# A change to a kernel

A Trainium2 kernel in raw Bass. Each change is traced through the code before it is run; then its result is given, and at the end why.

## The inputs

From the reference program:

~~~python
D_MODEL = 1024
BATCH = 1
SEQ = 256
DEPTH = 2
N_A_LAYERS = (DEPTH + 1) // 2
N_B_LAYERS = DEPTH // 2
DIFF_HEAD_DIM = 64
DIFF_V_DIM = 2 * DIFF_HEAD_DIM
DIFF_HEADS = D_MODEL // DIFF_V_DIM
MOBA_HEAD_DIM = 64
MOBA_HEADS = D_MODEL // MOBA_HEAD_DIM
MOBA_BLOCK = 256
MOBA_TOPK = 3
D_FF = 4 * D_MODEL
REL_BUCKETS = 32
REL_MAX_DIST = 128
REL_HEADS = 2 * DIFF_HEADS
Q_BLOCK = 128
DEEPNORM_ALPHA = (2 * DEPTH) ** 0.25
DEEPNORM_BETA = (8 * DEPTH) ** -0.25
LN_EPS = 1e-5
DEPTH_2 = 1
EPS = 1e-6
NEG_INF = -1e30
FORCE_SCORE = 1e9
ROPE_THETA = 500000.0
A_HEADS = 8
A_KV_HEADS = 2
A_HEAD_DIM = 64
A_ROPE_DIM = A_HEAD_DIM // 4
CMP_LEN = 32
CMP_STRIDE = 16
CMP_HIDDEN = 256
SLC_LEN = 64
SLC_TOPK = 16
WINDOW = 512
A_WIDTH = A_HEADS * A_HEAD_DIM
A_KV_WIDTH = A_KV_HEADS * A_HEAD_DIM
B_HEADS = 8
Q_LORA = 256
KV_LORA = 128
B_NOPE = 64
B_ROPE = 32
B_V = 64
B_QK = B_NOPE + B_ROPE
B_WIDTH = B_HEADS * B_V
MIX_WIDTH = A_WIDTH + B_WIDTH
IN_WIDTH = sum(IN_SIZES)
P_HEADS = 8
def setup_inputs(seed=0):
    out = dict(first_inputs(seed))
    for name, value in second_inputs(seed + 1).items():
        if name != "x":
            out[name + "_2"] = value
    return out
def setup_inputs(seed=0):
    import zlib
    import numpy as np
    out = dict(_drawn_inputs(seed))
    spreads = {}
    factors = {'lam_a': 8.0,
     'subln_a': 8.0,
     'norm1_gain_2': 3.508,
     'nsa_q_gain_2': 8.0,
     'nsa_kc_gain_2': 8.0,
     'nsa_ks_gain_2': 8.0,
     'nsa_kw_gain_2': 8.0,
     'mla_q_lora_gain_2': 8.0,
     'mla_kv_lora_gain_2': 6.851,
     'mla_q_gain_2': 8.0,
     'mla_k_gain_2': 8.0,
     'out_gain_a_2': 5.706,
     'out_gain_b_2': 5.029,
     'norm2_gain_2': 8.0,
     'peer_w_q_2': 5.319,
     'peer_sub_keys_2': 5.234,
     'peer_u_2': 5.833,
     'peer_v_2': 5.228}
    for name, (base, spread) in spreads.items():
        noise = np.random.default_rng([zlib.crc32(name.encode()), seed]).standard_normal(out[name].shape)
        drawn = base * np.exp(spread * noise) if base else spread * noise
        out[name] = __import__('jax').numpy.asarray(drawn.astype(out[name].dtype))
    for name, factor in factors.items():
        out[name] = (out[name] * factor).astype(out[name].dtype)
    return out
~~~

## The kernel

This version passes the check below. Parts that the changes do not touch are left out, as marked.

~~~python
from contextlib import ExitStack, contextmanager
import math
import numpy as np
import concourse.bass as bass
from concourse import mybir
F32 = mybir.dt.float32
F32R = mybir.dt.float32r
U32 = mybir.dt.uint32
I32 = mybir.dt.int32
ALU = mybir.AluOpType
ACT = mybir.ActivationFunctionType
X = mybir.AxisListType.X
P = 128
D = 1024
S = 256
NT = S // P
NB = D // P
HALF = 512
HEADS = 16
HD = 64
# ... lines 21 to 54 left out
def shape_constants():
# ... lines 56 to 65 left out
    count = np.broadcast_to(np.arange(TOPK), (P, TOPK))
    return np.concatenate([np.eye(P), causal, cmp_mask.reshape(P, -1), row_seen, count],
                          axis=1).astype(np.float32)
CO_ID, CO_CAUSAL, CO_CMP, CO_SEEN, CO_COUNT, CO_END = np.cumsum(
    [0, P, 384, 2 * NT * 2 * N_CMP, NT, TOPK]).tolist()
LAST_GROUPS = (0, 4), (4, 8), (8, 10), (10, 12), (12, 14), (14, 15), (15, 16)
class Count:
    def __init__(self, engine):
        self.engine = engine
# ... lines 75 to 77 left out
    def take(self, name, n=1):
        self.skip(name, n)
        return self.seen[name] if self.trip is None else self.trip * self.per[name] + self.seen[name]
    @contextmanager
    def loop(self, trips, **per):
        before = dict(self.seen)
# ... lines 84 to 87 left out
        for name in self.seen:
            taken = self.seen[name] - before.get(name, 0)
            assert taken == per.get(name, 0), (name, taken)
# ... lines 91 to 96 stand in the diff
    with ExitStack() as ctx:
        sems = {}
        def sem(name):
            if name not in sems:
                sems[name] = ctx.enter_context(nc.semaphore(name))
            return sems[name]
# ... lines 103 to 112 left out
        with ExitStack() as over:
# ... lines 114 to 116 left out
            act_low = split("act_low", [P, 2, HALF])
            act_sq = split("act_sq", [P, 2, HALF], F32)
            split("pad_to_sco_end", [P, 7280 - 6144], F32)
            w_split.append([split("w1_high", [P, 2048]), split("w1_low", [P, 2048])])
            hT_low = split("hT_low", [P, NB, S])
            hT_high = split("hT_high", [P, NB, S])
            act_high = split("act_high", [P, 2, HALF])
        with ExitStack() as over:
            hT_low_qkv = split("hT_low_qkv", [P, NB, S])
# ... lines 126 to 134 left out
        with ExitStack() as over:
            split("pad_to_arena", [P, 30088], F32)
            split_u = split("split_u", [P, 8192])
            split_v = split("split_v", [P, 8192])
# ... lines 139 to 144 left out
        hT = sb("hT", [P, NB, S])
        act = sb("act", [P, 2, HALF])
        relu = sb("relu", [P, 2, HALF])
        wide_gain = sb("wide_gain", [P, 3, D])
        ring = sb("ring", [P, 4, 2048])
        qkT = sb("qkT", [P, 2, 2, S])
# ... lines 151 to 153 left out
        omap = sb("omap", [P, NT, P])
        arena_u = sb("arena_u", [P, 8, D])
        ln_gb = arena_u[:, :, :].rearrange("p (s g) d -> p s g d", g=2)
        arena_v = sb("arena_v", [P, 8, D])
        av = arena_v[:, :, :].rearrange("p r d -> p (r d)")
        bias = av[:, 0:HEADS * S].rearrange("p (m k) -> p m k", m=HEADS)
        tmp = av[:, HEADS * 384:HEADS * 384 + 2048].rearrange("p (t d) -> p t d", t=NT)
# ... lines 161 to 168 stand in the diff
            small_at[0] += n
            return small[:, small_at[0] - n:small_at[0]]
        lam_in, lam_prod = tmp[:, 1, 0:256], tmp[:, 1, 256:320]
# ... lines 172 to 197 left out
        au = arena_u[:, :, :].rearrange("p r d -> p (r d)")
# ... lines 199 to 206 left out
        mqT = qkring[0:QK, 0, :].rearrange("p (h s) -> p h s", s=S)
        mkT = qkring[0:QK, 1, :].rearrange("p (h s) -> p h s", s=S)
        ones, settled = piece(1), piece(1)
        gain1_turned, gain2_turned, query_eps = piece(8), piece(8), piece(2)
        def pieces_r(*at):
            return [part[:, a:a + D] for part, a in at]
        w_out_high = [pieces_r((split_u, 0), (split_u, 1024)), pieces_r((split_v, 2048), (split_v, 3072)), pieces_r((split_u, 2048), (split_u, 3072)),
                      [w_split[1][0][:, cc * D:cc * D + D] for cc in range(2)]]
        w_out_low = [pieces_r((split_u, 5120), (split_u, 6144)), pieces_r((split_v, 4096), (split_v, 5120)), pieces_r((split_u, 4096), (split_u, 7168)),
                     [w_split[1][1][:, cc * D:cc * D + D] for cc in range(2)]]
        final_high, final_low = pieces_r((split_u, 0), (split_u, D)), pieces_r((split_v, 4096), (split_v, 5120))
        w_in_pairs = [[part[:, :] for part in w_split[1]], [split_v[:, at:at + 2048] for at in (0, 2048)],
                      [part[:, :] for part in w_split[0]]]
        w_in_place = (0, 1, 2, 0, 1, 2, 1, 0)
        w_in_names = [("w1", "w2", "w0")[n] for n in w_in_place]
        v_main = [[x[:, :] for x in pair] for pair in v_split]
        v_early = [[w_split[1][part][:, at:at + D] for part in range(2)] for at in (0, D)]
        v_parts = [[(v_main + [pieces_r((split_v, at), (split_v, at + D)) for at in (0, 2048)])[c % 4] for c in range(NB)],
                   v_early + [[qk_split[0][1][:, :], v_split[1][1][:, :]], v_main[0], pieces_r((split_u, 0), (split_u, D)),
                              pieces_r((split_v, 4096), (split_v, 5120))] + v_main]
        slots = [ring[:, 0, :], ring[:, 1, :], ring[:, 3, :], uv_proj[:, :]]
        slots += [au[:, 2048 * r:2048 * r + 2048] for r in range(4)]
        slots += [av[:, 2048:4096], av[:, 4096:6144], uv_mk[:, 0, :], uv_mk[:, 1, :], uv_gain[:, 0, :], uv_gain[:, 1, :],
# ... lines 230 to 235 left out
        zeros = omap[:, 0, :]
# ... lines 237 to 244 left out
        def bit(n, dt=F32):
# ... lines 246 to 248 left out
            return part if dt is F32 else part.bitcast(dt)
# ... lines 250 to 254 left out
        ps = [ctx.enter_context(nc.psum_tensor(f"ps{i}", [P, HALF], F32)) for i in range(8)]
        def rows(w, j, n=2):
            return w[j * n * P:(j + 1) * n * P, :].rearrange("(c p) n -> p c n", p=P)
        def cols(w, at, n=256):
# ... lines 259 to 262 left out
        rel_rows = nc.dram_tensor("rel_rows", (HEADS * 384,), F32, kind="Internal").ap()
# ... lines 264 to 266 left out
        def _(sp):
# ... lines 268 to 274 left out
            def load(where, slot, name, dst, *srcs, landed=None):
                if used.get(name):
                    sp.wait_ge(sem(name + "_used"), count.take(name + "_used"))
                used[name] = True
                for n, src in enumerate(srcs):
                    sp.dma_start(dst(where[:, slot, :], n), src).then_inc(sem(landed or name + "_landed"), 16)
# ... lines 281 to 294 left out
            def qk_chunks(w):
                by_row = w.rearrange("f p n -> p f n")
                with count.loop(3, qk0_used=1, qk1_used=1) as i:
                    for b in range(2):
                        load(qkring, b, f"qk{b}", whole,
                             by_row[:, bass.ds(i * 2 + (2 + b), 1), :].rearrange("p f n -> p (f n)"))
# ... lines 301 to 310 left out
            def down_rows(down, j):
                return down.rearrange("(j c p) n -> p j c n", p=P, c=2)[:, bass.ds(j, 1), :, :].rearrange(
                    "p j c n -> p (j c) n")
            sp.dma_start(bucket_sb, T["buckets"]).then_inc(sem("bias_in_landed"), 16)
            sp.dma_start(relb_sb[0:32, :], T["rel_bias"]).then_inc(sem("bias_in_landed"), 16)
            for t in range(NT):
# ... lines 317 to 323 stand in the diff
            qk_chunks(T["qk_a"])
            mlp_chunks(0)
            value_chunks(T["v_b"])
            count.skip("mlp_done")
            sp.wait_ge(sem("qk0_used"), count.take("qk0_used"))
            qk_chunk(T["qk_b"], 0)
            qk_chunk(T["qk_b"], 1)
            nat_chunks(w_out_b, landed="raw")
            qk_chunks(T["qk_b"])
            mlp_chunks(1)
            for j in range(8):
                if j == 4:
                    sp.wait_ge(sem("mlp_done"), count.take("mlp_done"))
                    sp.dma_start(w_uq.rearrange("p (c n) -> p c n", c=2), T["mla_w_uq_2"][0].rearrange("(c p) n -> p c n", p=P))\
                        .then_inc(sem("qk0_landed"), 16)
                    sp.dma_start(w_ukv, T["mla_w_ukv_2"][0]).then_inc(sem("qk1_landed"), 16)
# ... lines 340 to 343 left out
            for n, w1 in enumerate((T["cmp_k_w1_2"][0], T["cmp_v_w1_2"][0])):
                for j in range(2):
                    chunk(as_blocks(256), w1[j * D:(j + 1) * D, :].rearrange("(c p) n -> p c n", p=P))
                if n == 0:
                    sp.wait_ge(sem("flow_x0_ready"), count.take("flow_x0_ready"))
# ... lines 349 to 357 left out
            sp.wait_ge(sem("attention_done"), count.take("attention_done"))
            sp.dma_start(keys, T["peer_sub_keys_2"][0].rearrange("h t n d -> n (h t) d")).then_inc(sem("pe_table_landed"), 16)
            for j in range(P_HEADS):
                load(ring, PEER_SLOT, f"ring{PEER_SLOT}", lambda s, i: s, T["peer_wq"][j])
            sp.wait_ge(sem("y_ready"), count.take("y_ready", 2))
            sp.dma_start(out[0, 0:P, :], h[:, 0, :]).then_inc(sem("stored"), 16)
            for k in range(2):
                half = slice(k * HALF, (k + 1) * HALF)
                sp.wait_ge(sem("y_ready"), count.take("y_ready"))
                sp.dma_start(out[0, P:S, half], h[:, 1, half]).then_inc(sem("stored"), 16)
            sp.wait_ge(sem("stored"), count.take("stored", 48))
        @block.tensor
        def _(pe):
# ... lines 371 to 379 left out
            def turn_over(src, ready=None, split=False):
                for t in range(NT):
                    if ready:
                        pe.wait_ge(sem(ready), count.take(ready))
                    for c in range(NB):
                        last = pe.transpose(ps[4 + c // 2][:, (c % 2) * S + t * P:(c % 2) * S + t * P + P],
                                            src[:, t, c * P:(c + 1) * P], ident)
                        if t == NT - 1 and c % 2:
                            last.then_inc(sem("turned_s" if split else "turned_v" if c < 4 else "turned_a"), 1)
# ... lines 389 to 401 stand in the diff
                    if c % 2 == 0:
                        pe.wait_ge(sem("hT_split"), count.take("hT_split"))
# ... lines 404 to 415 left out
            def value_product(layer, c, k):
                last = product(ps[k][:, :], [x[:, c, (k // 2) * P:(k // 2) * P + P] for x in (hT_high, hT_low_qkv)],
                               [x[:, (k % 2) * HALF:(k % 2 + 1) * HALF] for x in v_parts[layer][c]],
# ... lines 419 to 422 left out
            def turn_tile(src, t):
                pe.wait_ge(sem("h_ready"), count.take("h_ready"))
                for c in range(NB):
                    last = pe.transpose(ps[4 + 2 * t + c // 4][:, (c % 4) * P:(c % 4 + 1) * P], src[:, t, c * P:(c + 1) * P],
# ... lines 427 to 429 left out
            def values_by_tile():
                turn_tile(h, 0)
                pe.wait_ge(sem("hT_split"), count.take("hT_split"))
# ... lines 433 to 440 left out
                pe.wait_ge(sem("hT_split"), count.take("hT_split", 2))
# ... lines 442 to 446 left out
                pe.wait_ge(sem("hT_split"), count.take("hT_split"))
# ... lines 448 to 458 left out
            def scores(q, k, banks, rows_of=lambda m: slice(64 * m, 64 * m + 64)):
                for m in range(2):
                    pe.matmul(ps[banks[m]][:, 0:P], q(m)[:, 0:P], k(m)[:, 0:P], start=True, stop=True)
                for m in range(2):
                    pe.matmul(ps[banks[m]][:, P:384], q(m)[:, P:S], k(m)[:, 0:S], start=True, stop=True)\
# ... lines 464 to 470 left out
            def weigh(b, v, dv):
                for m in range(2):
                    pe.wait_ge(sem("probT_v" if m == 0 else "probT_a"), count.take("probT_v" if m == 0 else "probT_a"))
                    o = ps[6 + b]
                    at = 2 * m * dv
                    pe.matmul(o[:, at:at + dv], probT[:, m, 0:P], v(m, 0), start=True, stop=True)
                    pe.matmul(o[:, at + dv:at + 2 * dv], probT[:, m, P:2 * P], v(m, 0), start=True, stop=False)
                    last = pe.matmul(o[:, at + dv:at + 2 * dv], probT[:, m, 2 * P:3 * P], v(m, 1),
                                     start=False, stop=True)
                last.then_inc(sem("weighed"), 1)
            def attend_block(f, b, dv, more=True):
# ... lines 482 to 510 stand in the diff
                with count.loop(3, qk_split0=2, qk_split1=2, qkT_ready=4, probs_ready=8, probT_v=2, probT_a=2) as i:
                    for b in range(2):
                        attend_block(i * 2 + b, b, dv)
                attend_block(6, 0, dv)
                attend_block(7, 1, dv, more=False)
# ... lines 516 to 519 left out
            def product(dst, a, b, start, stop):
                pe.matmul(dst, a[0], b[0], start=start, stop=False, skip_group_check=True)
                pe.matmul(dst, a[0], b[1], start=False, stop=False, skip_group_check=True)
                return pe.matmul(dst, a[1], b[0], start=False, stop=stop, skip_group_check=True)
            def split_natural():
                for j in range(4):
                    slot = (turn[0] + j) % 4
                    pe.wait_ge(sem("hT_split"), count.take("hT_split"))
                    order = [(cc, k) for k in range(4) for cc in range(2)] if j == 3 else \
                            [(cc, k) for cc in range(2) for k in range(4)]
                    for n, (cc, k) in enumerate(order):
# ... lines 531 to 535 left out
                        cut = slice(cc * D + (k % 2) * HALF, cc * D + (k % 2 + 1) * HALF)
# ... lines 537 to 544 left out
            def up(b, first=False, pair=1):
                for fb in range(2):
                    for c in range(NB):
                        if first and fb == 0 and c % 2 == 0:
                            pe.wait_ge(sem("hT_split"), count.take("hT_split"))
# ... lines 550 to 696 left out
            def out_and_first_choice():
                pe.wait_ge(sem("hT_split"), count.take("hT_split"))
                pe.wait_ge(sem("w0_split"), count.take("w0_split", 4))
# ... lines 700 to 705 left out
                pe.wait_ge(sem("hT_split"), count.take("hT_split", 2))
                pe.wait_ge(sem("w0_split"), count.take("w0_split", 2))
# ... lines 708 to 714 left out
                pe.wait_ge(sem("pe_table_landed"), count.take("pe_table_landed", 16))
# ... lines 716 to 730 left out
                pe.wait_ge(sem("hT_split"), count.take("hT_split"))
# ... lines 732 to 766 left out
            def hybrid_attention():
# ... lines 768 to 781 left out
                pe.wait_ge(sem("hT_split"), count.take("hT_split"))
# ... lines 783 to 789 left out
                pe.wait_ge(sem("hT_split"), count.take("hT_split", 3))
# ... lines 791 to 914 left out
            pe.matmul(ps[0][0:HEADS, 0:384], relb_sb, bucket_sb, start=True, stop=True).then_inc(sem("bias_rows_ready"), 1)
# ... lines 916 to 918 left out
            attention_layer(P, first=True)
# ... lines 920 to 932 left out
        def _(sc):
            count = Count(sc)
            def take_turned():
                for c in range(2, 4):
                    sc.wait_ge(sem("turned_a"), count.take("turned_a"))
                    sc.activation(hT[:, 2 * c:2 * c + 2, :], ps[4 + c][:, :].rearrange("p (c s) -> p c s", c=2), ACT.Copy)\
                        .then_inc(sem("hT_a"), 1)
            def take_tile(t):
                for c in range(2, 4):
                    sc.wait_ge(sem("turned_a"), count.take("turned_a"))
# ... lines 943 to 953 stand in the diff
                    sc.wait_ge(sem(free), count.take(free))
                for half in range(2):
                    part = slice(half * D, min((half + 1) * D, width))
                    sc.activation(w_split[pair][0][:, part], ring[:, slot, part], ACT.Copy)\
                        .then_inc(sem("w_high"), 1)
            def take_tile_high(t):
                for n in range(2):
                    sc.wait_ge(sem("turned_s"), count.take("turned_s"))
                    sc.activation(hT_high[:, 4 * n:4 * n + 4, t * P:(t + 1) * P],
                                  ps[4 + 2 * t + n][:, :].rearrange("p (c s) -> p c s", c=4), ACT.Copy)\
                        .then_inc(sem("hT_high"), 1)
            def v_high(layer, c, free=None):
# ... lines 966 to 969 left out
                sc.activation(v_parts[layer][c][0], ring[:, c // 2, (c % 2) * D:(c % 2 + 1) * D], ACT.Copy)\
                    .then_inc(sem("w_high"), 1)
            def qk_high(b, part):
                if part == 0:
                    sc.wait_ge(sem(f"qk{b}_landed"), count.take(f"qk{b}_landed", 16))
                sc.activation(qk_split[part][0][:, :], qkring[:, b, part * D:(part + 1) * D], ACT.Copy)\
                    .then_inc(sem("w_high"), 1)
# ... lines 977 to 1007 left out
            def take_probT():
                sc.wait_ge(sem("probT_a_turned"), count.take("probT_a_turned"))
                sc.activation(probT[:, 1, :], ps[3][:, 0:384], ACT.Copy).then_inc(sem("probT_a"), 1)
# ... lines 1011 to 1025 left out
            def attention_layer(first=False):
                if first:
                    sc.wait_ge(sem("bias_rows_ready"), count.take("bias_rows_ready"))
                    sc.activation(bias_rows, ps[0][0:HEADS, 0:384], ACT.Copy).then_inc(sem("bias_rows_set"), 1)
                    v_high(0, 0)
                    take_turned_high()
# ... lines 1032 to 1048 left out
                for part in range(2):
                    qk_high(0, part)
                count.skip("acc_ready", 2)
# ... lines 1052 to 1062 stand in the diff
                qk_high(1, 1)
                with count.loop(3, sco_ready=8, proj_ready=4, probT_a_turned=2, qk0_landed=16, qk1_landed=16):
                    attend_block(0)
                    attend_block(1)
                attend_block(0, split=False)
                attend_block(1, more=False, split=False)
            def final_split():
# ... lines 1070 to 1079 stand in the diff
                count.skip("acc_ready", 4)
                layer_norm()
                take_turned_high()
                split_high(2, 1, "w1_used")
                def step(b, more=True, first=False):
                    if first:
                        split_high(2 * b + 1, 0, "up_ready")
                    elif more:
                        split_high(2 - 2 * b, 1, "up_ready")
                    else:
                        final_split()
                        sc.wait_ge(sem("up_ready"), count.take("up_ready"))
                    sc.activation(relu[:, b, :], ps[4 + b][:, :], ACT.Relu).then_inc(sem("relu_ready"), 1)
                    sc.wait_ge(sem("relu_ready"), count.take("relu_ready"))
                    sc.activation(act_high[:, b, :], relu[:, b, :], ACT.Square).then_inc(sem("act_high"), 1)
                    if more and not first:
                        split_high(2 * b + 1, 0, "w0_used")
                step(0, first=True)
                with count.loop(N_CHUNK // 2 - 1, up_ready=2, relu_ready=2, w0_used=2, raw0_landed=16, raw1_landed=16,
                                raw2_landed=16, raw3_landed=16):
                    step(1)
                    step(0)
                step(1, more=False)
                count.skip("acc_ready", 4)
# ... lines 1104 to 1115 left out
            def turned_high(n, bank):
                half, t = divmod(n, NT)
                sc.wait_ge(sem("turned_s"), count.take("turned_s"))
                sc.activation(hT_high[:, 4 * half:4 * half + 4, t * P:(t + 1) * P],
                              ps[bank][:, :].rearrange("p (c s) -> p c s", c=4), ACT.Copy).then_inc(sem("hT_high"), 1)
# ... lines 1121 to 1125 left out
            def out_and_first_choice():
# ... lines 1127 to 1133 left out
                sc.activation(keysT_first, ps[4][:, 0:2 * P], ACT.Copy).then_inc(sem("keysT_ready"), 1)
# ... lines 1135 to 1137 left out
                for n, bank in enumerate((4, 5, 0, 1)):
                    at = slice(2 * P + n * HALF, min(2 * P + (n + 1) * HALF, 2048))
                    sc.wait_ge(sem("keys_turned"), count.take("keys_turned"))
                    sc.activation(keysT[:, at], ps[bank][:, 0:at.stop - at.start], ACT.Copy).then_inc(sem("keysT_ready"), 1)
                square_sum(1)
                take_rows(1, 3)
                sc.activation(hT[:, :, 0:P], hT_first, ACT.Copy).then_inc(sem("keysT_ready"), 1)
# ... lines 1145 to 1192 left out
            def hybrid_attention():
# ... lines 1194 to 1213 left out
                sc.activation(loraT[:, 2, :], ps[2][:, 0:S], ACT.Copy).then_inc(sem("loraT_ready"), 1)
# ... lines 1215 to 1257 left out
                def take_low_rank(n, bank):
                    sc.wait_ge(sem("m_turned_a"), count.take("m_turned_a"))
                    sc.activation((mqT, mkT)[n % 2][:, 2 * (n // 2):2 * (n // 2) + 2, :],
                                  ps[bank][0:QK, :].rearrange("p (h s) -> p h s", h=2), ACT.Copy).then_inc(sem("mT_a"), 1)
# ... lines 1262 to 1265 left out
                sc.activation(c_probT, ps[7][:, :], ACT.Copy).then_inc(sem("c_probT_a"), 1)
# ... lines 1267 to 1278 left out
            attention_layer(first=True)
            def in_high(c, free=None):
                sc.wait_ge(sem(f"raw{c % 4}_landed"), count.take(f"raw{c % 4}_landed", 16))
                if free:
                    sc.wait_ge(sem(free), count.take(free))
# ... lines 1284 to 1290 stand in the diff
            sc.wait_ge(sem("small_landed"), count.take("small_landed", 16 * N_SMALL))
            in_high(0)
# ... lines 1293 to 1304 left out
        def _(po):
# ... lines 1306 to 1308 left out
            po.memset(neg_half, -0.5).then_inc(sem("pool_cleared"), 1)
            po.wait_ge(sem("pool_cleared"), count.take("pool_cleared"))
# ... lines 1311 to 1320 stand in the diff
                po.dma_start(ln_gb[:, s, 1, :], to_partitions(T[b][layer])).then_inc(sem("ln_landed"), 16)
            def power(dst, src, ready, done):
                po.wait_ge(sem(ready), count.take(ready))
                po.tensor_tensor(dst, src, neg_half[:, 0:src.shape[-1]] if len(src.shape) == 2 else neg_half, ALU.pow)\
# ... lines 1325 to 1336 left out
            loads = [(pos_i[:, 0:2], bass.AP(pos.tensor, 0, [[1, P], [P, NT]])),
                     (pos_i[0:15, 2:3], bass.AP(pos.tensor, 31, [[16, N_CMP], [1, 1]])),
                     (pos_i[15:30, 2:3], bass.AP(pos.tensor, 31, [[16, N_CMP], [1, 1]])),
# ... lines 1340 to 1344 left out
                     (cmp_posT[0:HD, :], bass.AP(T["cmp_pos_2"].tensor, 0, [[1, HD], [2 * HD, 16]])),
                     (cmp_posT[HD:P, :], bass.AP(T["cmp_pos_2"].tensor, HD, [[1, HD], [2 * HD, 16]])),
# ... lines 1347 to 1351 left out
            for dst, src in loads:
                po.dma_start(dst, src, allow_slow_non_contiguous=True).then_inc(sem("small_landed"), 16)
# ... lines 1354 to 1356 left out
            for dst, src in ((wide_gain[:, 1, 0:HALF], "out_gain_a_2"),
                             (wide_gain[:, 1, HALF:D], "out_gain_b_2"), (wide_gain[:, 2, :], "norm2_gain_2")):
                po.dma_start(dst, to_partitions(T[src][0])).then_inc(sem("gains_landed"), 16)
# ... lines 1360 to 1377 left out
            for part in halves:
                po.tensor_tensor(w_in_pairs[1][1][:, part], ring[:, 1, part], w_in_pairs[1][0][:, part].bitcast(F32),
                                 ALU.subtract).then_inc(sem("w2_split"), 1)
# ... lines 1381 to 1399 left out
            def rope(x):
# ... lines 1401 to 1407 left out
                po.tensor_tensor(x1, part[0], part[1], ALU.subtract).then_inc(sem("rope_step"), 1)
# ... lines 1409 to 1415 left out
            def split_out(j, slot, landed, between=lambda cc: None):
                po.wait_ge(sem(landed), count.take(landed, 16))
                for cc in range(2):
                    po.tensor_copy(w_out_high[j][cc], ring[:, slot, cc * D:(cc + 1) * D]).then_inc(sem("rope_step"), 1)
                    po.wait_ge(sem("rope_step"), count.take("rope_step"))
                    po.tensor_tensor(w_out_low[j][cc], ring[:, slot, cc * D:(cc + 1) * D], w_out_high[j][cc].bitcast(F32),
                                     ALU.subtract).then_inc(sem("rope_step"), 1)
                    po.wait_ge(sem("rope_step"), count.take("rope_step"))
                    po.sem_inc(sem("w0_split"), 1)
# ... lines 1425 to 1488 left out
        def _(ve):
# ... lines 1490 to 1498 left out
            def take_rows(t, bank):
                ve.wait_ge(sem("turned_v"), count.take("turned_v"))
# ... lines 1501 to 1512 stand in the diff
                    part = slice(half * D, min((half + 1) * D, width))
                    ve.tensor_tensor(w_split[pair][1][:, part], ring[:, slot, part],
                                     w_split[pair][0][:, part].bitcast(F32), ALU.subtract)\
                        .then_inc(sem(f"w{pair}_split"), 1)
            def take_tile_low(t, low=hT_low):
                for n in range(2):
                    ve.wait_ge(sem("hT_high"), count.take("hT_high"))
                    part = slice(4 * n, 4 * n + 4)
                    ve.tensor_tensor(low[:, part, t * P:(t + 1) * P], ps[4 + 2 * t + n][:, :].rearrange("p (c s) -> p c s", c=4),
                                     hT_high[:, part, t * P:(t + 1) * P].bitcast(F32), ALU.subtract).then_inc(sem("hT_split"), 1)
            def v_low(layer, c):
                ve.wait_ge(sem("w_high"), count.take("w_high"))
                high, low = v_parts[layer][c]
                ve.tensor_tensor(low, ring[:, c // 2, (c % 2) * D:(c % 2 + 1) * D], high.bitcast(F32), ALU.subtract)\
                    .then_inc(sem(f"w{c % 2}_split"), 1)
            def qk_low(b, part):
                ve.wait_ge(sem("w_high"), count.take("w_high"))
                ve.tensor_tensor(qk_split[part][1][:, :], qkring[:, b, part * D:(part + 1) * D],
                                 qk_split[part][0][:, :].bitcast(F32), ALU.subtract).then_inc(sem(f"qk_split{part}"), 1)
# ... lines 1532 to 1547 left out
            def differential(f, b, meanwhile=lambda: None):
# ... lines 1549 to 1581 left out
            def attend_block(f, b, finish, first=False, split=True):
                add_rel_bias(b, f)
                if first:
                    take_probT(b)
                else:
                    finish(f - 1, 1 - b, lambda: take_probT(b))
# ... lines 1588 to 1590 left out
            def attention_layer(finish):
                layer = 0 if finish is differential else 1
                v_low(layer, 0)
                if layer == 0:
                    take_turned_low(hT_low_qkv)
# ... lines 1596 to 1599 left out
                else:
                    v_low(1, 1)
                    layer_norm_by_tile(1, meanwhile=[lambda: take_tile_low(0, hT_low_qkv), lambda: v_low(1, 2)])
                    v_low(1, 3)
                    take_tile_low(1, hT_low_qkv)
                for c in range(4, NB):
                    v_low(layer, c)
                qk_low(0, 0)
                qk_low(0, 1)
                for k in range(2):
# ... lines 1610 to 1625 stand in the diff
            def add_out(t):
                for k in range(2):
                    ve.wait_ge(sem("acc_ready"), count.take("acc_ready"))
                    part = h[:, t, k * HALF:(k + 1) * HALF]
# ... lines 1630 to 1632 left out
            def residual(t, k):
                ve.wait_ge(sem("acc_ready"), count.take("acc_ready"))
                part = h[:, t, k * HALF:(k + 1) * HALF]
# ... lines 1636 to 1673 left out
                centre(s, 1)
                then(scale(s, 1))
                ve.sem_inc(sem("h_ready"), 1)
# ... lines 1677 to 1683 stand in the diff
                layer_norm(s)
                take_turned_low()
                split_low(2, 1)
                def step(b, more=True, first=False):
                    if first:
                        split_low(2 * b + 1, 0)
                    elif more:
                        split_low(2 - 2 * b, 1)
                    else:
                        for half in range(2):
                            ve.wait_ge(sem("w_high"), count.take("w_high"))
                            ve.tensor_tensor(final_low[half], ring[:, 3, half * D:(half + 1) * D], final_high[half].bitcast(F32),
                                             ALU.subtract).then_inc(sem("w1_split"), 1)
                    ve.wait_ge(sem("relu_ready"), count.take("relu_ready"))
                    then(ve.tensor_tensor(act_sq[:, b, :], relu[:, b, :], relu[:, b, :], ALU.mult))
                    ve.wait_ge(sem("act_high"), count.take("act_high"))
                    ve.tensor_tensor(act_low[:, b, :], act_sq[:, b, :], act_high[:, b, :].bitcast(F32), ALU.subtract)\
                        .then_inc(sem("act_ready"), 1)
                    if more and not first:
                        split_low(2 * b + 1, 0)
                step(0, first=True)
                with count.loop(N_CHUNK // 2 - 1, w_high=8, relu_ready=2, act_high=2, v_chain=2):
                    step(1)
                    step(0)
                step(1, more=False)
# ... lines 1709 to 1720 left out
            def in_low(c):
                high, low = w_in_pairs[w_in_place[c]]
                for a, z in ((0, D), (D, C_END)):
                    ve.wait_ge(sem("w_high"), count.take("w_high"))
# ... lines 1725 to 1753 left out
            def hybrid_attention():
# ... lines 1755 to 1853 left out
                ve.tensor_tensor(by_row, by_row, spread(c_peak, (1, 16), (0, 30)), ALU.subtract).then_inc(sem("c_sco_ready"), 1)
# ... lines 1855 to 1878 left out
                def finish(u, b, tiles=range(NT)):
# ... lines 1880 to 1882 left out
                    for m in range(2):
                        for t in tiles:
                            src = ps[6 + b][:, (2 * m + t) * HD:(2 * m + t + 1) * HD]
                            at = (0 if u < 8 else HALF) + (2 * f + m) * HD
                            dst = nat[:, t, at:at + HD]
# ... lines 1888 to 1911 left out
                def turned_low(n, bank):
                    half, t = divmod(n, NT)
                    part = (slice(4 * half, 4 * half + 4), slice(t * P, (t + 1) * P))
                    ve.wait_ge(sem("hT_high"), count.take("hT_high"))
                    ve.tensor_tensor(hT_low[:, part[0], part[1]], ps[bank][:, :].rearrange("p (c s) -> p c s", c=4),
                                     hT_high[:, part[0], part[1]].bitcast(F32), ALU.subtract).then_inc(sem("hT_split"), 1)
                def last_low(cc):
                    ve.wait_ge(sem("w_high"), count.take("w_high"))
                    ve.tensor_tensor(w_out_low[3][cc], ring[:, 1, cc * D:(cc + 1) * D], w_out_high[3][cc].bitcast(F32),
                                     ALU.subtract).then_inc(sem("w1_split"), 1)
# ... lines 1922 to 2207 left out
def kernel(**inputs):
# ... lines 2209 to 2211 left out
    arrays = {name: np.ascontiguousarray(value) for name, value in inputs.items()}
    peer_u, peer_v, peer_w_q = (arrays.pop(f"peer_{name}_2")[0] for name in ("u", "v", "w_q"))
    arrays.update(peer_uv=np.concatenate([peer_u, peer_v], axis=1),
                  peer_wq=np.ascontiguousarray(peer_w_q.reshape(NB, P, P_HEADS, 256).transpose(2, 1, 0, 3)
                                               .reshape(P_HEADS, P, 2048)))
    def by_chunk(w):
        return np.ascontiguousarray(w.reshape(4, 2, P, D).transpose(0, 2, 1, 3).reshape(4, P, 2 * D))
    def by_head_pair(q, k):
        both = np.stack([q, k]).reshape(2, NB, P, NB, P)
# ... lines 2221 to 2228 stand in the diff
        dram[name] = nc.dram_tensor("in_" + name, a.shape, mybir.dt.from_np(a.dtype), kind="ExternalInput").ap()
    out = nc.dram_tensor("out_y", (1, S, D), F32, kind="ExternalOutput").ap()
# ... lines 2231 to 2233 left out
~~~

## The check

Each version is built for the chip and then run in the instruction-level simulator with its race detector on. The run must end, and the outputs must be finite and agree with the reference within bounds. A version can fail by a data race, a semaphore race, a deadlock, NaN or inf, wrong values, a read of memory that it has not written, or a refusal by the build. The simulator fills memory that was never written with NaN and refuses most reads of bytes that still belong to an earlier tile.

## Change 1, to the kernel above

~~~diff
--- before.py
+++ after.py
@@ -91,6 +91,8 @@
             self.seen[name] += taken * (trips - 1)
 def spread(ap, *dims):
     return bass.AP(ap.tensor, ap.offset, [list(ap.ap[0])] + [list(d) for d in dims])
+def tokens_reversed(ap, *dims):
+    return bass.AP(ap.tensor, ap.offset + P - 1, [list(ap.ap[0])] + [list(d) for d in dims] + [[P, NT], [-1, P]])
 def to_partitions(row, n=P):
     return bass.AP(row.tensor, row.offset, [[0, n]] + [list(d) for d in row.ap])
 def build(nc, T, out):
@@ -161,8 +163,6 @@
         bucket_sb = tmp[0:33, 0, 0:384]
         relb_sb = tmp[0:33, 0, 384:400]
         bias_rows = tmp[0:HEADS, 0, 512:896]
-        windows = arena_u[:, :, :].rearrange("p r d -> p (r d)")[:, 0:HEADS * S]
-        mirror = omap[:, 0, :]
         small = sb("small", [P, 1952])
         small_at = [0]
         def piece(n):
@@ -317,7 +317,6 @@
                 sp.dma_start(h[:, t, :], x_t[:, t, :]).then_inc(sem("x_landed"), 16)
             sp.dma_start(const[:, :], T["const"]).then_inc(sem("const_landed"), 16)
             value_chunks(T["v_a"])
-            sp.dma_start(mirror, T["mirror"]).then_inc(sem("pe_table_landed"), 16)
             qk_chunk(T["qk_a"], 0)
             qk_chunk(T["qk_a"], 1)
             nat_chunks(w_out_a, landed="raw")
@@ -389,13 +388,16 @@
             def hT_ready():
                 pe.wait_ge(sem("hT_v"), count.take("hT_v", 2))
                 pe.wait_ge(sem("hT_a"), count.take("hT_a", 2))
-            def project(b, part):
+            def project(b, part, reverse=False):
                 pe.wait_ge(sem(f"qk_split{part}"), count.take(f"qk_split{part}"))
                 if part == 1:
                     pe.sem_inc(sem(f"qk{b}_used"), 1)
                 for c in range(NB):
+                    turned = [x[:, c, :] for x in (hT_high, hT_low_qkv)]
+                    if reverse:
+                        turned = [tokens_reversed(x) for x in turned]
                     last = product(ps[4 + part][:, 0:S], [x[:, c * P:(c + 1) * P] for x in qk_split[part]],
-                                   [x[:, c, :] for x in (hT_high, hT_low_qkv)], start=(c == 0), stop=(c == NB - 1))
+                                   turned, start=(c == 0), stop=(c == NB - 1))
                 last.then_inc(sem("proj_ready"), 1)
             def values():
                 for c in range(NB):
@@ -482,29 +484,17 @@
                 pe.wait_ge(sem("qkT_ready"), count.take("qkT_ready", 2))
                 scores(lambda m: qkT[64 * m:64 * m + 64, b, 0, :], lambda m: qkT[64 * m:64 * m + 64, b, 1, :], (0, 1))
                 if more:
-                    project(1 - b, 0)
+                    project(1 - b, 0, reverse=(dv == P))
                 turn_probs(b)
                 if more:
                     project(1 - b, 1)
                 weigh(b, lambda m, t: val[:, t, bass.ds(f * P + (m * 64 if dv == 64 else 0), dv)], dv)
-            def bias_tables():
-                pe.wait_ge(sem("rel_rows_moved"), count.take("rel_rows_moved", 32))
-                pe.wait_ge(sem("pe_table_landed"), count.take("pe_table_landed", 16))
-                for n in range(8):
-                    side = "v" if n % 2 == 0 else "a"
-                    if n >= 4:
-                        pe.wait_ge(sem(f"bias_{side}"), count.take(f"bias_{side}"))
-                    pe.matmul(ps[4 + n % 4][:, :], mirror, windows[:, n * HALF:(n + 1) * HALF], start=True, stop=True)\
-                        .then_inc(sem(f"bias_turned_{side}"), 1)
-                pe.wait_ge(sem("bias_v"), count.take("bias_v"))
-                pe.wait_ge(sem("bias_a"), count.take("bias_a"))
             def attention_layer(dv, first=False):
                 if first:
                     values()
-                    bias_tables()
                 else:
                     values_by_tile()
-                project(0, 0)
+                project(0, 0, reverse=first)
                 project(0, 1)
                 pe.wait_ge(sem("val_v"), count.take("val_v", 2))
                 pe.wait_ge(sem("val_a"), count.take("val_a", 2))
@@ -943,11 +933,15 @@
                     sc.activation(hT[:, 2 * c:2 * c + 2, t * P:(t + 1) * P],
                                   ps[(4, 0)[t] + c][:, 0:S].rearrange("p (c s) -> p c s", c=2), ACT.Copy)\
                         .then_inc(sem("hT_a"), 1)
-            def take_turned_high():
+            def take_turned_high(reverse=False):
                 for c in range(4):
                     sc.wait_ge(sem("turned_s"), count.take("turned_s"))
-                    sc.activation(hT_high[:, 2 * c:2 * c + 2, :], ps[4 + c][:, :].rearrange("p (c s) -> p c s", c=2),
-                                  ACT.Copy).then_inc(sem("hT_high"), 1)
+                    dst, src = hT_high[:, 2 * c:2 * c + 2, :], ps[4 + c][:, :]
+                    if reverse:
+                        dst, src = spread(dst, (S, 2), (P, NT), (1, P)), tokens_reversed(src, (S, 2))
+                    else:
+                        src = src.rearrange("p (c s) -> p c s", c=2)
+                    sc.activation(dst, src, ACT.Copy).then_inc(sem("hT_high"), 1)
             def split_high(slot, pair, free=None, width=2048):
                 sc.wait_ge(sem(f"raw{slot}_landed"), count.take(f"raw{slot}_landed", 16))
                 if free:
@@ -1052,11 +1046,6 @@
                 for k in range(2):
                     sc.wait_ge(sem("acc_ready"), count.take("acc_ready"))
                     sc.activation(val[:, 1, k * HALF:(k + 1) * HALF], ps[2 + k][:, :], ACT.Copy).then_inc(sem("val_a"), 1)
-                if first:
-                    for n in (1, 3, 5, 7):
-                        sc.wait_ge(sem("bias_turned_a"), count.take("bias_turned_a"))
-                        sc.activation(bias[:, 2 * n:2 * n + 2, :], ps[4 + n % 4][:, :].rearrange("p (m k) -> p m k", m=2),
-                                      ACT.Copy).then_inc(sem("bias_a"), 1)
                 take_projection(0, 0)
                 qk_high(1, 0)
                 take_projection(0, 1)
@@ -1070,10 +1059,10 @@
                 sc.wait_ge(sem("raw3_landed"), count.take("raw3_landed", 16))
                 for half in range(2):
                     sc.activation(final_high[half], ring[:, 3, half * D:(half + 1) * D], ACT.Copy).then_inc(sem("w_high"), 1)
-            def out_and_mlp():
+            def out_and_mlp(reverse=False):
                 split_high(0, 0)
                 split_high(1, 1)
-                take_turned_high()
+                take_turned_high(reverse)
                 split_high(2, 0, "w0_used")
                 split_high(3, 1, "w1_used")
                 split_high(0, 0, "w0_used")
@@ -1284,7 +1273,7 @@
                 for a, z in ((0, D), (D, C_END)):
                     sc.activation(w_in_pairs[w_in_place[c]][0][:, a:z], ring[:, c % 4, a:z], ACT.Copy, scale=gain1_turned[:, c:c + 1])\
                         .then_inc(sem("w_high"), 1)
-            out_and_mlp()
+            out_and_mlp(reverse=True)
             count.skip("w0_used")
             attention_layer()
             out_and_mlp()
@@ -1311,10 +1300,8 @@
             po.wait_ge(sem("bias_rows_set"), count.take("bias_rows_set"))
             po.dma_start(bass.AP(rel_rows.tensor, 0, [[384, HEADS], [1, 384]]), bias_rows).then_inc(sem("rel_rows_moved"), 16)
             po.wait_ge(sem("rel_rows_moved"), count.take("rel_rows_moved", 16))
-            po.dma_start(windows.rearrange("p (m k) -> p m k", m=HEADS),
-                         bass.AP(rel_rows.tensor, 0, [[1, P], [384, HEADS], [1, S]])).then_inc(sem("rel_rows_moved"), 16)
-            po.wait_ge(sem("bias_turned_v"), count.take("bias_turned_v", 4))
-            po.wait_ge(sem("bias_turned_a"), count.take("bias_turned_a", 4))
+            po.dma_start(bias, bass.AP(rel_rows.tensor, 0, [[1, P], [384, HEADS], [1, S]])).then_inc(sem("rel_rows_moved"), 16)
+            po.wait_ge(sem("val_v"), count.take("val_v", 2))
             for s, (g, b, layer) in enumerate((("ln1_g", "ln1_b", 0), ("ln2_g", "ln2_b", 0), ("ln1_g", "ln1_b", 1),
                                                ("ln2_g", "ln2_b", 1))):
                 po.dma_start(ln_gb[:, s, 0, :], to_partitions(T[g][layer])).then_inc(sem("ln_landed"), 16)
@@ -1501,12 +1488,17 @@
                 ve.tensor_tensor(hT_first[:, 0:4, :] if t == 0 else hT[:, 0:4, P:S],
                                  ps[bank][:, :].rearrange("p (c s) -> p c s", c=4), spread(gain2_turned, (1, 4), (0, P)),
                                  ALU.mult).then_inc(sem("hT_v"), 1)
-            def take_turned_low(low=hT_low):
+            def take_turned_low(low=hT_low, reverse=False):
                 for c in range(4):
                     ve.wait_ge(sem("hT_high"), count.take("hT_high"))
                     part = slice(2 * c, 2 * c + 2)
-                    ve.tensor_tensor(low[:, part, :], ps[4 + c][:, :].rearrange("p (c s) -> p c s", c=2),
-                                     hT_high[:, part, :].bitcast(F32), ALU.subtract).then_inc(sem("hT_split"), 1)
+                    dst, src, high = low[:, part, :], ps[4 + c][:, :], hT_high[:, part, :].bitcast(F32)
+                    if reverse:
+                        dst, high = (spread(x, (S, 2), (P, NT), (1, P)) for x in (dst, high))
+                        src = tokens_reversed(src, (S, 2))
+                    else:
+                        src = src.rearrange("p (c s) -> p c s", c=2)
+                    ve.tensor_tensor(dst, src, high, ALU.subtract).then_inc(sem("hT_split"), 1)
             def split_low(slot, pair, width=2048):
                 for half in range(2):
                     ve.wait_ge(sem("w_high"), count.take("w_high"))
@@ -1610,16 +1602,10 @@
                     ve.wait_ge(sem("acc_ready"), count.take("acc_ready"))
                     ve.tensor_copy(val[:, 0, k * HALF:(k + 1) * HALF], ps[k][:, :]).then_inc(sem("val_v"), 1)
                 count.skip("acc_ready", 2)
-                if finish is differential:
-                    for n in (0, 2, 4, 6):
-                        ve.wait_ge(sem("bias_turned_v"), count.take("bias_turned_v"))
-                        ve.tensor_copy(bias[:, 2 * n:2 * n + 2, :], ps[4 + n % 4][:, :].rearrange("p (m k) -> p m k", m=2))\
-                            .then_inc(sem("bias_v"), 1)
                 qk_low(1, 0)
                 qk_low(1, 1)
                 if finish is differential:
-                    ve.wait_ge(sem("bias_v"), count.take("bias_v", 4))
-                    ve.wait_ge(sem("bias_a"), count.take("bias_a", 4))
+                    ve.wait_ge(sem("rel_rows_moved"), count.take("rel_rows_moved", 32))
                 for f in range(8):
                     attend_block(f, f % 2, finish, first=(f == 0), split=(f < 6))
                 finish(7, 1)
@@ -1677,7 +1663,7 @@
             def out_and_mlp(s):
                 split_low(0, 0)
                 split_low(1, 1)
-                take_turned_low()
+                take_turned_low(reverse=(s == 0))
                 split_low(2, 0)
                 split_low(3, 1)
                 split_low(0, 0)
@@ -2221,8 +2207,7 @@
         return np.ascontiguousarray(both.transpose(3, 2, 0, 1, 4).reshape(NB, P, 2 * D))
     w_in_a, w_kv, w_q = arrays.pop("w_in_a")[0], arrays.pop("w_kv_shared"), arrays.pop("w_q_b")[0]
     arrays.update(v_a=by_chunk(w_in_a[:, 2 * D:]), qk_a=by_head_pair(w_in_a[:, :D], w_in_a[:, D:2 * D]),
-                  v_b=by_chunk(w_kv[:, D:]), qk_b=by_head_pair(w_q, w_kv[:, :D]),
-                  mirror=np.eye(P, dtype=np.float32)[::-1].copy())
+                  v_b=by_chunk(w_kv[:, D:]), qk_b=by_head_pair(w_q, w_kv[:, :D]))
     arrays.update(const=shape_constants(), buckets=bucket_table(), freqs=rope_frequencies())
     dram = {}
     for name, a in arrays.items():
~~~

### Trace

1. The hunks in order.
 - `tokens_reversed`: new access-pattern helper, offset +127, dims `[128,2],[-1,128]`.
 - `windows` (arena_u 0:4096) and `mirror` (omap) are removed, with the mirror load and its `pe_table_landed` increment.
 - PE `project` gains `reverse`, for part 0 of layer 0. `bias_tables` goes, with its matmuls into banks 4-7 and its waits.
 - ACT `take_turned_high(reverse)`, passed in the first `out_and_mlp`; the ACT bias copies go.
 - Pool: the second rel_rows DMA now writes `bias` directly; the `bias_turned_*` waits become `val_v` 2.
 - DVE `take_turned_low(reverse)` for `s == 0`; the DVE bias copies go; the `bias_v`/`bias_a` waits become `rel_rows_moved` 32.
 - Host: the `mirror` array goes.

2. Are the reversed patterns in bounds? `x[:, c, :]` holds 256 elements. Index = 127 + 128t - j: t=0 gives 127..0, and t=1 gives 255..128. For PSUM with `(S, 2)`, the last run goes from 127+256+128 = 511 down to 384, inside the 512-word bank. The partition stays in dim 0 and the rest are element steps along the partition. In bounds.

3. Is the intended algebra right in layer 0? The old path gave bias row p = windows row 127-p. The new bias row p is windows row p, from `[[1, P], [384, HEADS], [1, S]]`; its last index is 15*384+127+255 = 6142, below 6144. Query column j of tile t is token 128t+127-j, because `turned` is the moving operand, so row p needs the old row 127-p, which is what the new bias holds. K and V stay in order. The attention output rows come out reversed within each tile, and the reversed PSUM read in `take_turned_high(reverse)` restores them: `dst` forward `(S,2),(P,NT),(1,P)`, source backward. DVE pairs the same source with a forward `high`. The layer-0 algebra agrees.

4. Do the semaphores balance? `pe_table_landed` loses one increment of 16 on SP and one take of 16 on PE. The `bias_turned_*` names go on PE, ACT, DVE and Pool together, and `bias_v` and `bias_a` on PE, ACT and DVE. `rel_rows_moved` receives 16+16; Pool waits for 16 before the second DMA starts, and DVE waits for 32, which only both complete transfers can supply. DVE's `val_v` now has Pool as a reader as well as PE; in layer 0 it reaches 2 after both copies. These balance.

5. PSUM banks 4-7 after `bias_tables` is removed: `project(0, 0, reverse=first)` writes bank 4. Layer 0's transposes used banks 4-7, drained by ACT and DVE before `hT_split`, on which `if c % 2 == 0: pe.wait_ge(sem("hT_split")...` waits inside `values`. DVE's `hT_split` increment comes after its read, and that read follows ACT's through `hT_high`. Closed by that wait.

6. What else lives in the bytes of `bias` when the DMA now lands? `bias = av[:, 0:HEADS * S]` is arena_v words 0:4096. The overlay `split("pad_to_arena", [P, 30088], F32)`, followed by `split_u` and `split_v` of 8192 words each, is an allocation stack released before the real tensors. `arena_u` and `arena_v` are likewise consecutive and 8*1024 = 8192 words each. So `split_v` is the F32R view of arena_v. Part of the allocation list is left out, so the 30088 cannot be summed, but the name and both sizes agree. Layer 1's parts also choose `(split_v, 4096)` and above, avoiding 0:4096, as a live bias would require.

7. Who uses split_v 0:4096 in layer 0? `v_parts[0]` is `(v_main + [pieces_r((split_v, at), (split_v, at + D)) for at in (0, 2048)])[c % 4]`. With two `v_main` pairs, as the modulo 4 implies:
 - c=0,1: `v_main`.
 - c=2: high split_v 0:1024, low 1024:2048.
 - c=3: high 2048:3072, low 3072:4096.
 - c=6,7: the same bytes again.

 ACT `v_high` writes the high half, DVE `v_low` writes the low half, and PE `value_product` reads both as moving operands. All of arena_v 0:4096 is therefore in use during `values`.

8. What orders the new DMA against that? Pool executes `po.wait_ge(sem("bias_rows_set"), ...)`, starts the copy to `rel_rows`, waits for `rel_rows_moved` 16, then starts `po.dma_start(bias, ...)`. ACT increments `bias_rows_set` on its very first copy, before `v_high(0, 0)`. Nothing in that chain depends on any `v_high`, `v_low` or value product. The guard `po.wait_ge(sem("val_v"), count.take("val_v", 2))` stands after the DMA and protects only the `ln_gb` loads.

 Could omitted Pool lines protect it? The printed hunk joins `bias_rows_set` to the DMA without a gap. A wait placed before that, for the end of the values, would still need its own take, and the printed first Pool take of `val_v` is 2, the layer-0 count, after the DMA. No earlier ordering is shown.

9. Was the old order safe? The old DMA wrote arena_u 0:4096. Bias itself was written by DVE and ACT after `bias_turned_*`, incremented by PE matmuls issued after all of `values()`. The Trainium skill's TensorE page states that matmuls start and complete in program order, so those increments followed the last reads of split_v. The removed `bias_turned` waits carried that order; `rel_rows_moved` 32 orders only DVE's later reads of bias.

10. In time: the two small DMAs take a few microseconds from the kernel's start, while eight 4 KiB-per-partition chunks are split and multiplied. The DMA into 0:4096 is unordered with writes of c=2,3,6,7 on ACT and DVE and with PE's reads. The DMA page of the Trainium skill gives only the completion semaphore as an order, and no engine waits on it before `qk_low(1, 1)` in DVE. The overlap needs no rare schedule to be unordered.

11. Second fault: layer 1. `attend_block` calls `add_rel_bias(b, f)` for every `finish`, with no layer argument, and bias is loaded once. In layer 1, `project(0, 0, reverse=first)` and `reverse=(dv == P)` are both false (dv 64), so natural-order queries would meet rows mirrored for reversed queries. The body of `add_rel_bias` is left out, but the printed call points to wrong values there too.

12. Ranking: the bias DMA against the value splits comes in layer 0's opening, ahead of any output comparison, and is unordered on every schedule. The layer-1 mismatch would come later. The forecast is a data race on arena_v words 0:4096.

Verdict before the run: it fails with a data race (chance of passing: 4 in 100).

### Result

The version failed with a data race.

~~~text
RaceCondition: Single-core race (core 0)
WRITE(arena_v) without proper synchronization with prior op READ(split_v) which is DVE instruction #19, but this WRITE is only synchronized with DVE instructions through #2. The current op is SDMA packets on SWDGE queue 0 (qPoolDynamic) engines 0,1,2,3,4,5,6,7,8,9,10,11,12,13,14,15 (#3 on engine 0).
Prior Instruction I-5968 : DVE TensorTensor wait:S[w_high]>=7 out=[dt.float32r@split_v_set+1024:[[8192, 128], [1, 1024]]] in=[dt.float32@ring_set+6144:[[8192, 128], [1, 1024]], dt.float32@split_v_set:[[8192, 128], [1, 1024]]] op=AluOpType.subtract  update:S[w0_split]++1
Current Instruction I-5181 :  PL DMACopy wait:S[rel_rows_moved]>=16 out=[dt.float32@arena_v_set:[[8192, 128], [256, 16], [1, 256]]] in=[dt.float32@rel_rows_set:[[1, 128], [384, 16], [1, 256]]] queue=qPoolDynamic mode=Copy oob_is_err=True cce_op=AluOpType.bypass single_packet=False ant_dge_precooked=False  update:S[rel_rows_moved]+=16
~~~

## Trying a fix

Steps 7 and 8 found it: I-5181, Pool's `bias` DMA, overwrites `split_v` that I-5968 still reads, ordered only through DVE #2. Values must finish first; `val_v` misses banks 2 and 3, so `val_a` joins. Step 11's mirrored bias needs layer 1 reversed too.

~~~diff
--- before.py
+++ after.py
@@ -485,5 +485,5 @@
                 scores(lambda m: qkT[64 * m:64 * m + 64, b, 0, :], lambda m: qkT[64 * m:64 * m + 64, b, 1, :], (0, 1))
                 if more:
-                    project(1 - b, 0, reverse=(dv == P))
+                    project(1 - b, 0, reverse=True)
                 turn_probs(b)
                 if more:
@@ -495,5 +495,5 @@
                 else:
                     values_by_tile()
-                project(0, 0, reverse=first)
+                project(0, 0, reverse=True)
                 project(0, 1)
                 pe.wait_ge(sem("val_v"), count.take("val_v", 2))
@@ -1277,5 +1277,5 @@
             count.skip("w0_used")
             attention_layer()
-            out_and_mlp()
+            out_and_mlp(reverse=True)
             sc.wait_ge(sem("small_landed"), count.take("small_landed", 16 * N_SMALL))
             in_high(0)
@@ -1301,6 +1301,7 @@
             po.dma_start(bass.AP(rel_rows.tensor, 0, [[384, HEADS], [1, 384]]), bias_rows).then_inc(sem("rel_rows_moved"), 16)
             po.wait_ge(sem("rel_rows_moved"), count.take("rel_rows_moved", 16))
+            po.wait_ge(sem("val_v"), count.take("val_v", 2))
+            po.wait_ge(sem("val_a"), count.take("val_a", 2))
             po.dma_start(bias, bass.AP(rel_rows.tensor, 0, [[1, P], [384, HEADS], [1, S]])).then_inc(sem("rel_rows_moved"), 16)
-            po.wait_ge(sem("val_v"), count.take("val_v", 2))
             for s, (g, b, layer) in enumerate((("ln1_g", "ln1_b", 0), ("ln2_g", "ln2_b", 0), ("ln1_g", "ln1_b", 1),
                                                ("ln2_g", "ln2_b", 1))):
@@ -1664,5 +1665,5 @@
                 split_low(0, 0)
                 split_low(1, 1)
-                take_turned_low(reverse=(s == 0))
+                take_turned_low(reverse=True)
                 split_low(2, 0)
                 split_low(3, 1)
~~~

Both `val` counts follow the last layer-0 products, and those follow every value split, so the DMA is ordered after all uses of the overlay. Neither copy waits for Pool, so no cycle appears. Both layers now pair reversed queries with the mirrored bias, and both outputs are restored at the first transpose. The left-out bodies of `add_rel_bias` and layer 1's `finish`, any later Pool take of `val_a`, and the reversed patterns, still unproven in the run, remain the risks. Chance of passing: 80 in 100.

The patched version passed the check.

The race detector found no race in the patched version; it was not run on a chip. The DMA wait cures the fault and gives up the table load's overlap with the values. `val_a` 2 alone follows the last products, so "Both `val` counts follow" is false of `val_v`. Another way is to move the `split_v` pieces of `v_parts[0]` to the freed `arena_u` words; the `ln_gb` loads, which overwrite those words, would then need the `val_a` wait. The layer 1 hunks rest on the left-out `add_rel_bias`; no run tested them alone.

## Why change 1 failed

The rule is that of the message: a DMA's write needs synchronization with a compute engine's prior reads of its bytes. The Trainium skill's page on the architecture states that engines run in parallel and synchronize only through semaphores. Before the change, DVE and ACT wrote `bias` after `bias_turned_*`, raised by matmuls issued after `values()`.

A chip would be harmed (not run): the early table can be overwritten by the splits, or the splits by the table.

The trace in hindsight. The forecast was right. Steps 7 and 8 decided it, and both hold. Step 10 is wrong to call both DMAs small: the first moves 16*384*4 bytes, 24 KiB, but the second moves 128*4096*4 bytes, 2 MiB. The missing order does not depend on their size, so the verdict stands.

Step 6 took the aliasing from names and sizes because allocation lines are left out; the message settles it, pairing `arena_v` with `split_v`. Step 7's two `v_main` pairs agree with the high part at `split_v` 0 being read together with ring offset 6144, slot 3, which is chunk 6.

Step 11's layer-1 fault rests on the left-out body of `add_rel_bias` and on an unprinted dv. No run shows it, because the race stopped the failing version first and the patched version reverses the queries of both layers.

To carry over. When a table is loaded straight to its final place instead of through a staging copy, list every overlay name for the destination bytes, and check that a wait before the DMA starts, not after it, covers every earlier read and write under those names.
